# A change to a kernel

A Trainium2 kernel in raw Bass. Each change is traced through the code before it is run; then its result is given, and at the end why.

## The inputs

From the reference program:

~~~python
D_MODEL = 2048
BATCH = 1
SEQ = 256
DEPTH = 1
DEC_BATCH = 8
DEC_SEQ = 4
PAST_LEN = 2048
PAGE_SIZE = 128
RW_HEAD = 64
RW_WIDTH = D_MODEL // 2
RW_HEADS = RW_WIDTH // RW_HEAD
RW_DECAY_RANK = 64
RW_ICLR_RANK = 64
RW_COLS = 3 * RW_WIDTH + RW_DECAY_RANK + RW_ICLR_RANK
RW_SPLITS = (RW_WIDTH, 2 * RW_WIDTH, 3 * RW_WIDTH, 3 * RW_WIDTH + RW_DECAY_RANK)
GN_EPS = 64e-5
ML_HEADS = 4
ML_V_WIDTH = D_MODEL // 2
ML_QK_WIDTH = ML_V_WIDTH // 2
ML_DV = ML_V_WIDTH // ML_HEADS
ML_DQK = ML_QK_WIDTH // ML_HEADS
ML_CHUNK = 64
ML_COLS = 2 * ML_QK_WIDTH + 2 * ML_V_WIDTH + 2 * ML_HEADS
ML_SPLITS = (ML_QK_WIDTH, 2 * ML_QK_WIDTH, 2 * ML_QK_WIDTH + ML_V_WIDTH,
             2 * ML_QK_WIDTH + 2 * ML_V_WIDTH, 2 * ML_QK_WIDTH + 2 * ML_V_WIDTH + ML_HEADS)
POOL_WIDTH = D_MODEL // 2
POOL_WINDOWS = (2, 4, 8, 16)
POOL_GROUPS = len(POOL_WINDOWS)
POOL_GW = POOL_WIDTH // POOL_GROUPS
POOL_BUF = max(POOL_WINDOWS) - 1
N_BRANCH = 3
GATE_COLS = N_BRANCH * D_MODEL
~~~

The reference program's inputs, by name, type and shape:

~~~text
x_prompt: float32 [1, 256, 2048]
x_sample: float32 [8, 4, 2048]
cache_mem_k: float32 [1, 8, 256, 4, 128]
cache_mem_v: float32 [1, 8, 256, 4, 128]
state_rwkv_s: float32 [1, 8, 16, 64, 64]
state_rwkv_shift: float32 [1, 8, 3200]
state_mlstm_c: float32 [1, 8, 4, 128, 256]
state_mlstm_n: float32 [1, 8, 4, 128]
state_mlstm_m: float32 [1, 8, 4]
state_pool: float32 [1, 8, 15, 1024]
mem_prompt: float32 [1, 256, 2048]
g_mix: float32 [1, 2048]
w_in: float32 [1, 2048, 13448]
rw_mu: float32 [1, 3200]
rw_w0: float32 [1, 1024]
rw_w2: float32 [1, 64, 1024]
rw_a0: float32 [1, 1024]
rw_a2: float32 [1, 64, 1024]
rw_k_k: float32 [1, 1024]
rw_k_a: float32 [1, 1024]
rw_r_k: float32 [1, 1024]
rw_gn_w: float32 [1, 1024]
rw_gn_b: float32 [1, 1024]
ml_b_i: float32 [1, 4]
ml_b_f: float32 [1, 4]
ml_gn_w: float32 [1, 1024]
pool_w: float32 [1, 4, 256, 256]
pool_scale: float32 [1, 1024]
w_up_rwkv: float32 [1, 1024, 2048]
w_up_mlstm: float32 [1, 1024, 2048]
w_up_pool: float32 [1, 1024, 2048]
w_out: float32 [1, 2048, 2048]
g_xa: float32 [1, 2048]
g_mem: float32 [1, 2048]
xa_wq: float32 [1, 2048, 512]
xa_wk: float32 [1, 2048, 512]
xa_wv: float32 [1, 2048, 512]
xa_wo: float32 [1, 512, 2048]
g_moe: float32 [1, 2048]
moe_wr1: float32 [1, 2048, 4]
moe_br1: float32 [1, 4]
moe_wr2: float32 [1, 2048, 32]
moe_br2: float32 [1, 32]
moe_wg: float32 [1, 32, 2048, 256]
moe_wu: float32 [1, 32, 2048, 256]
moe_wd: float32 [1, 32, 256, 2048]
g_final: float32 [2048]
~~~

## The kernel

This version passes the check below. Parts that the changes do not touch are left out, as marked.

~~~python
from contextlib import ExitStack
import numpy as np
import concourse.bass as bass
from concourse import mybir
F32 = mybir.dt.float32
F32R = mybir.dt.float32r
ALU = mybir.AluOpType
ACT = mybir.ActivationFunctionType
AX = mybir.AxisListType
P = 128
D = 2048
KD = D // P
NPR = 256
# ... lines 14 to 17 left out
KH = HALF // P
# ... lines 19 to 26 left out
XH = 4
WORK = 11680
FRONT = 11504
GATE_SLOT, UP_SLOT, OUT_SLOT = (1, 0), (2, 3), (1, 2, 0)
NE = 32
SLOT = 4096
# ... lines 33 to 60 left out
    at, o = {}, 0
    for n, a in c.items():
        at[n] = (o, o + a.shape[1])
# ... lines 64 to 73 left out
class Steps:
    def __init__(self, ctx, nc, name, steps):
        self.sem = ctx.enter_context(nc.semaphore(name))
        self.steps = list(steps)
        assert len(set(self.steps)) == len(self.steps)
        self.place = {s: n + 1 for n, s in enumerate(self.steps)}
        self.n = len(self.steps)
        self.next = 0
        self.lap = 0
    def at(self, step, i=0):
        return (i + self.lap) * self.n + self.place[step]
    def done(self, ins, step):
        assert self.steps[self.next % self.n] == step, (step, self.steps[self.next % self.n])
        self.next += 1
        ins.then_inc(self.sem, 1)
    def left_out(self, eng, step, i, count=1):
        assert self.steps[self.next % self.n] == step
        eng.wait_ge(self.sem, self.at(step, i) - 1)
        self.next += count
        eng.sem_inc(self.sem, count)
NPAST = RWT * NB + KH * NB * BUF
def program(nc, A, O):
    with ExitStack() as ctx:
        at = {}
# ... lines 98 to 100 left out
        def rounded(name, shape, over, words=0):
            return nc.alloc_sbuf_tensor_at(name, shape, F32R, offset=at[over] + 4 * words)
        def placed(name, shape, over, words=0):
            return nc.alloc_sbuf_tensor_at(name, shape, F32, offset=at[over] + 4 * words)
        def sem(name, c=ctx):
            return c.enter_context(nc.semaphore(name))
        const = sb("const", [P, CONST.shape[1]])
        param = sb("param", [P, NPARAM])
        ring = sb("ring", [P, 4, SLOT])
        xn = sb("xn", [P, KD, T])
        mrg = sb("mrg", [P, KD, T])
        ps = ctx.enter_context(nc.psum_tensor("ps", [P, 8, 512], F32))
        def K(name, rows=P, a=0, b=None, base=0):
            lo, hi = CONST_AT[name]
            return const[base:base + rows, lo + a:(hi if b is None else lo + b)]
        def par(name, i=0):
            if isinstance(i, int):
                return param[:, PARAM_AT[name] + i:PARAM_AT[name] + i + 1]
            return param[:, bass.ds(i + PARAM_AT[name], 1)]
        gate_slots, up_slots = [sem(f"gate_slot{s}") for s in range(2)], [sem(f"up_slot{s}") for s in range(2)]
        shift_out = sem("shift_out")
# ... lines 122 to 127 stand in the diff
            o_ml = sb("o_ml", [P, KH, T], mix)
            o_pool = sb("o_pool", [P, KH, T], mix)
            rstd = sb("rstd", [P, T], mix)
            x_h, x_l = rounded("x_high", [P, KD, T], "xn"), rounded("x_rest", [P, KD, T], "mrg")
            x_new = rounded("x_rest_late", [P, KD, T], "o_ml")
            with ExitStack() as c:
                front = sb("front", [P, FRONT], c)
                stage_front(nc, ctx, A, O, locals())
            stage_rwkv(nc, ctx, A, O, locals())
            work = sb("work", [P, WORK], mix)
            cross = cross_places(locals())
# ... lines 139 to 142 left out
POOL_TILES, LORA, GIF, Q0, K0, V0, O0, RW0, TILES = 8, 8, 9, 10, 14, 18, 26, 34, 58
PLACES = (2, 2, 1, 1, 2)
def stage_front(nc, ctx0, A, O, env):
    ring, xn, mrg, ps, const, param, K, par, rwx, o_ml, o_pool, rounded, placed = (
        env[k] for k in "ring xn mrg ps const param K par rwx o_ml o_pool rounded placed".split())
    with ExitStack() as ctx:
        sem = lambda n: ctx.enter_context(nc.semaphore(n))
# ... lines 150 to 152 left out
        raw, w_rest = placed("w_raw", [P, SLOTS, KD, P], "ring"), rounded("w_rest", [P, SLOTS, KD, P], "ring")
        high = rounded("w_high", [P, 2, KD, P], "ring", 6144)
# ... lines 155 to 186 left out
        loaded, past, constants_in, small_in, pool_w = (sem(f"f_{n}") for n in "loaded past const small poolw".split())
        x_in = [sem(f"f_x{n}") for n in range(4)]
        slot = [sem(f"f_slot{s}") for s in range(SLOTS)]
        squares, rooted, summed, variance, inverse = (sem(f"f_{n}") for n in "squares rooted summed var inverse".split())
        x_high, x_rest, w_high, w_low, high_used, tile_done, evac, carried = (
            sem(f"f_{n}") for n in "xh xl wh wl used tile evac carried".split())
# ... lines 193 to 199 left out
        dve_steps = ["fx", "ig", "mn", "lf", "bcum", "g", "gmax", "M", "m", "wd", "wl"]
# ... lines 201 to 209 left out
        q = Steps(ctx, nc, "f_pe", pe_steps)
        v = Steps(ctx, nc, "f_dve", dve_steps + ["o3"])
        a = Steps(ctx, nc, "f_act", act_steps)
        g_ = Steps(ctx, nc, "f_pool", pool_steps + ["pout", "ktm0", "ktm1", "gain", "y0", "o0", "ktm2", "y1", "o1", "ktm3", "y2", "o2", "y3"])
        def bank(t):
            return t if t < POOL_TILES else (2, 6)[t % 2]
        def tiles_at(h, place):
            first = O0 + 8 * h + sum(PLACES[:place])
# ... lines 218 to 234 left out
        def _(sp):
# ... lines 236 to 260 left out
            for t in range(SLOTS, TILES):
# ... lines 262 to 277 left out
            sp.wait_ge(tile_done, TILES - 2)
            sp.dma_start(whole[:, 2048:4096], A["w_g1"][0, 1, :, :]).then_inc(env["gate_slots"][1], 16)
            sp.wait_ge(tile_done, TILES - 1)
            for n in range(2):
                sp.dma_start(whole[:, 6144 + 1024 * n:7168 + 1024 * n], A["w_u1"][0, n, :, :]).then_inc(env["up_slots"][n], 16)
            sp.wait_ge(tile_done, TILES)
# ... lines 284 to 292 left out
        def _(pe):
            mm, ident = nc.tensor.matmul, K("ident")
            def tile(t):
# ... lines 296 to 299 left out
                for k in range(KD):
# ... lines 301 to 303 left out
                    mm(o, high[:, t % 2, k, :], x_h[:, k, :], start=(k == 0), stop=False)
                    ins = mm(o, high[:, t % 2, k, :], x_l[:, k, :], start=False, stop=False)
# ... lines 306 to 445 left out
        def _(act):
            fn = nc.scalar.activation
            def split(t):
                if t >= TILES:
                    return
                act.wait_ge(slot[t % SLOTS], 16 * (t // SLOTS + 1))
                if t >= 2:
                    act.wait_ge(w_low, t - 1)
                    act.wait_ge(high_used, t - 1)
                fn(high[:, t % 2, :, :], raw[:, t % SLOTS, :, :], ACT.Copy).then_inc(w_high, 1)
# ... lines 456 to 462 left out
            def gate_weights():
# ... lines 464 to 467 left out
                act.wait_ge(v.sem, v.at("wl"))
# ... lines 469 to 483 left out
            def splits(h, place):
                for t in tiles_at(h, place):
                    split(t + 1)
# ... lines 487 to 491 left out
            for t in range(-1, O0):
                split(t + 1)
# ... lines 494 to 545 left out
            act.wait_ge(evac, TILES)
            fn(sout[:, :, :], rwx[:, :, NPR:XW:5], ACT.Copy).then_inc(shifted, 1)
        @block.vector
        def _(dve):
            ts, tt, stt = nc.vector.tensor_scalar, nc.vector.tensor_tensor, nc.vector.scalar_tensor_tensor
            def rest(t):
                dve.wait_ge(w_high, t + 1)
                tt(w_rest[:, t % SLOTS, :, :], raw[:, t % SLOTS, :, :], high[:, t % 2, :, :], ALU.subtract).then_inc(w_low, 1)
# ... lines 554 to 565 left out
            def step(t):
                rest(t)
# ... lines 568 to 575 left out
            def gate_rows():
# ... lines 577 to 579 left out
                v.done(tt(lf, lf, ln, ALU.subtract), "lf")
# ... lines 581 to 583 left out
                v.done(tt(g, ig, bcum, ALU.subtract), "g")
# ... lines 585 to 594 left out
                v.done(tt(seq(wprev), m_prev.unsqueeze(2).to_broadcast([4, NB, NL]), seq(M), ALU.subtract), "wd")
                ts(ws[:, 0:NPR], g[:, 0:NPR], M[:, NPR - 1:NPR], None, ALU.subtract)
                v.done(tt(seq(ws), seq(g), seq(M)[:, :, NL - 1:NL].to_broadcast([4, NB, NL]), ALU.subtract), "wl")
            def distances(h):
                gp = lambda c, n=P: gt[0:n, 8 * c + h:8 * c + h + 1]
                dve.wait_ge(q.sem, q.at(f"b{h}"))
                ts(expo[:, 0:NPR], ps[:, 1, 0:NPR], gp(0), 0.0, ALU.subtract, ALU.max)
                ts(expo[:, NPR:384], ps[:, 1, P:NPR], gp(1), 0.0, ALU.subtract, ALU.max)
                v.done(ts(expo[0:NSM, 384:416], ps[0:NSM, 1, NPR:T], gp(2, NSM), 0.0, ALU.subtract, ALU.max), f"x{h}")
# ... lines 604 to 657 left out
            for k in range(KD):
                dve.wait_ge(x_high, k + 1)
                stt(out=x_l[:, k, :], in0=x[:, k, :], scalar=par("g_mix", k), in1=x_h[:, k, :], op0=ALU.mult,
                    op1=ALU.subtract).then_inc(x_rest, 1)
            for t in range(SUM_AFTER + 2):
                rest(t)
# ... lines 664 to 670 left out
            for t in range(SUM_AFTER + 2, O0):
                rest(t)
# ... lines 673 to 701 left out
            evacuate(TILES - 1)
# ... lines 703 to 706 left out
        def _(pool):
# ... lines 708 to 730 left out
            for h in H:
# ... lines 732 to 754 left out
                tt(d[:, :, 0:NPR], d[:, :, 0:NPR], x_[:, :, BUF:PS0], ALU.subtract)
                for k in range(2):
                    dd = d[:, k, NPR:T].rearrange("p (b l) -> p b l", b=NB)
                    ins = tt(dd, dd, x_[:, k, PS0:PW].rearrange("p (b r) -> p b r", b=NB)[:, :, BUF:BUF + NL], ALU.subtract)
# ... lines 759 to 792 left out
def stage_rwkv(nc, ctx0, A, O, env):
    ring, xn, mrg, ps, const, param, K, par, rwx, o_ml, o_pool, rounded, placed = (
        env[k] for k in "ring xn mrg ps const param K par rwx o_ml o_pool rounded placed".split())
    with ExitStack() as ctx:
        sem = lambda n: ctx.enter_context(nc.semaphore(n))
        sb = lambda n, s: ctx.enter_context(nc.sbuf_tensor(n, s, F32))
# ... lines 799 to 821 left out
        w_rest, high = rounded("r_rest", [P, 2, KD, P], "ring"), rounded("r_high", [P, KD, P], "ring", 4096)
        x_h, x_old, x_new = env["x_h"], env["x_l"], env["x_new"]
        x_l, x_le = rounded("rx_low", [P, KD - 1, T], "ring", 8192), rounded("rx_low_end", [P, T], "x_low_end")
        low = lambda k: x_l[:, k, :] if k < KD - 1 else x_le[:, :]
        scratch = whole[:, 8192 + (KD - 1) * T:4 * SLOT]
# ... lines 827 to 849 left out
        q = Steps(ctx, nc, "w_pe", pe_steps)
# ... lines 851 to 864 left out
        v = Steps(ctx, nc, "w_dve", dve_steps)
# ... lines 866 to 871 left out
        a = Steps(ctx, nc, "w_act", act_steps)
# ... lines 873 to 875 left out
        g_ = Steps(ctx, nc, "w_pool", pool_steps + ["nx", "m1"])
# ... lines 877 to 881 left out
        N = KH
# ... lines 883 to 938 left out
        def _(pe):
            mm, ident = nc.tensor.matmul, K("ident")
            pe.sem_inc(q.sem, q.n)
            with pe.Fori(0, N) as i:
                def filler(name, lo, hi):
# ... lines 944 to 964 left out
                    for t in range(lo, hi):
                        k = t // 2 if t < 2 * KD else t - 2 * KD
                        if t < 2 * KD:
                            ins = mm(o, high[:, k, :], low(k) if t % 2 else x_h[:, k, :], start=(t == 0), stop=False)
# ... lines 969 to 1149 left out
        def _(act):
# ... lines 1151 to 1157 left out
            with act.Fori(0, N) as i:
                def split(name, lo=0, hi=KD):
                    n = order.index(name)
                    if lo == 0:
                        act.wait_ge(gate_slots[n % 2], i * 32 + 16 * (n // 2) + 16)
                        act.wait_ge(q.sem, q.at("H" + order[n - 1], i if n else i - 1))
                        act.wait_ge(v.sem, v.at("l" + order[n - 1], i if n else i - 1))
                    ins = fn(high[:, lo:hi, :], raw[:, n % 2, lo:hi, :], ACT.Copy)
                    if hi == KD:
                        a.done(ins, "h" + name)
# ... lines 1168 to 1170 left out
                split("00")
# ... lines 1172 to 1179 left out
                split("01")
# ... lines 1181 to 1192 left out
                split("10")
                for l in range(1, 7):
# ... lines 1195 to 1200 left out
                    if l == 2:
                        split("11", 0, 8)
                    if l == 3:
                        tanh("10")
                        split("11", 8, 16)
# ... lines 1206 to 1231 left out
        def _(dve):
# ... lines 1233 to 1244 left out
            tt(dx[:, 0:XW - 1], rwx[:, 24, 0:XW - 1], rwx[:, 24, 1:XW], ALU.subtract).then_inc(dxd, 1)
# ... lines 1246 to 1250 left out
            for n, (out, row) in enumerate(((k, 8), (r, 0))):
                tt(dx[:, 0:XW - 1], rwx[:, row, 0:XW - 1], rwx[:, row, 1:XW], ALU.subtract).then_inc(dxd, 1)
# ... lines 1253 to 1258 left out
            with dve.Fori(0, N) as i:
# ... lines 1260 to 1263 left out
                def rest(name, lo, hi):
# ... lines 1265 to 1267 left out
                    ins = tt(w_rest[:, b, lo:hi, :], raw[:, b, lo:hi, :], high[:, lo:hi, :], ALU.subtract)
# ... lines 1269 to 1276 left out
                v.done(tt(dx[:, 0:XW - 1], x[:, 0:XW - 1], x[:, 1:XW], ALU.subtract), "dx_v")
                W("dx_v")
                v.done(mix(x, v_, par("mu", i + 16)), "us_v")
                rest("00", 0, 8)
# ... lines 1281 to 1289 left out
                for c in H:
                    ins = ts(er[:, c * P:(c + 1) * P], er[:, c * P:(c + 1) * P], cen[:, c:c + 1], None, ALU.subtract)
                v.done(ins, "csc")
                W("csc")
                v.done(tt(csm, er, sg, ALU.subtract), "csm")
                WQ("ss")
                v.done(ts(ek, ps[:, 4, 0:T], 1e-24, None, ALU.max), "ssm")
                rest("00", 8, 16)
# ... lines 1298 to 1317 left out
                rest("01", 0, 16)
                v.done(ts(a_, a_, 1.0, par("k_a", i), ALU.subtract, ALU.mult), "ka")
# ... lines 1320 to 1349 left out
                for l in LV:
                    if l == 0:
# ... lines 1352 to 1354 left out
                        v.done(tt(um, one4, xm[:, 0, :, :], ALU.subtract), "u0")
                        WQ("z0")
                        v.done(tt(tm, one4, j4(ps[:, 6, :]), ALU.subtract), "t0")
                        v.done(tt(su[:, :, :], one2, sxm[:, 0, :, :], ALU.subtract), "su0")
                        WQ("sz0")
                        v.done(tt(st_[:, :, :], one2, h2(ps[0:NSM, 4, 0:64]), ALU.subtract), "st0")
                        continue
                    if l == 1:
                        rest("10", 0, 16)
                    if l < 6:
                        WQ(f"t{l}")
                        v.done(tt(tm, tm, j4(ps[:, 2, :]), ALU.subtract), f"t{l}")
                    WQ(f"u{l}")
                    v.done(tt(um, um, j4(ps[:, 3, :]), ALU.subtract), f"u{l}")
                    if l == 1:
                        WQ("su1")
                        v.done(tt(su[:, :, :], su[:, :, :], h2(ps[0:NSM, 5, 0:64]), ALU.subtract), "su1")
                    if l == 2:
                        scaled("10")
                        for n, out, off in (("k", k, 9), ("r", r, 1)):
                            x = rwx[:, bass.ds(i + off, 1), :].rearrange("p o x -> p (o x)")
                            v.done(tt(dx[:, 0:XW - 1], x[:, 0:XW - 1], x[:, 1:XW], ALU.subtract), f"dx_{n}")
# ... lines 1377 to 1383 left out
                    if l == 4:
                        rest("11", 0, 8)
                    if l == 5:
                        rest("11", 8, 16)
# ... lines 1388 to 1447 left out
                pool.wait_ge(v.sem, v.at("m11", i))
                m = mrg[:, bass.ds(i * 2 + 1, 1), :].rearrange("p o t -> p (o t)")
                g_.done(tt(m, m, gtmp[:, :], ALU.add), "m1")
            pool.wait_ge(q.sem, q.at("U11", N - 1))
            for k in range(10, KD):
                nc.gpsimd.tensor_copy(x_new[:, k, :], low(k)).then_inc(xl_out, 1)
def of_own_seq(x):
    return x.rearrange("p (b n) -> p b n", n=NSM + NL)[:, :, 0:NL]
def cross_places(env):
    placed, rounded = env["placed"], env["rounded"]
    vc0 = placed("vc0", [P, NB, XH, P], "work", 4096)
    vc1 = placed("vc1", [P, NB, XH, P], "ring", OUT_SLOT[11 % 3] * SLOT)
    return dict(kc=[placed("kc0", [P, 2, NB, MEM], "ring", 3 * SLOT), placed("kc1", [P, 2, NB, MEM], "o_ml")], vc=[vc0, vc1],
                mkt=placed("mkt", [P, XH, MEM], "rwx"), mv=placed("mv", [P, 2, XH * P], "rwx", XH * MEM),
                qt=placed("qt", [P, XH, NPR], "work", 9600), qs=placed("qs", [P, XH * 256 + 32], "work", 10624), high=rounded("gw_high", [P, 2, KD, P], "work"))
ROWS = (P, P, NSM)
AHEAD_ROWS = 5
def expert_places(env):
    placed, rounded = env["placed"], env["rounded"]
    half = {n: placed(f"half_{n}", [P, SLOT], over, words) for n, over, words in (
        ("a", "ring", 0), ("b", "ring", 3 * SLOT), ("c", "rwx", 0), ("d", "work", SLOT), ("e", "ring", SLOT), ("f", "ring", 2 * SLOT))}
    return dict(
        halves=[(half["a"], half["b"]), (half["c"], half["d"]), (half["e"], half["f"])],
        wr=placed("wr", [P, KD, 36], "rwx", 4688), br=placed("br", [P, 36], "rwx", 5264), x2t=placed("x2t", [P, 3, D], "rwx", 5896),
        y=placed("y_row", [P, AHEAD_ROWS, T], "mrg"), acc=placed("x_acc", [P, 3 * P], "work", 8192),
        square=placed("x_square", [P, 3 * P], "work", 8576))
def load_half(sp, A, env, n, j, u):
    src = A["w_egu"][bass.ds(j, 1), n, :, :] if n < 4 else A["w_ed"][bass.ds(j, 1), n - 4, :, :]
    src = src.rearrange("o p n -> (o p) n")
    sp.dma_start(env["late"]["halves"][n % 3][u][:, :], src[:, u * SLOT:(u + 1) * SLOT]).then_inc(env["expert_slots"][n % 3][u], 16)
def stage_merge(nc, ctx0, A, O, env):
    ring, xn, mrg, ps, const, K, par, rwx, rounded, placed = (
        env[k] for k in "ring xn mrg ps const K par rwx rounded placed".split())
    res = xn
    places = env["cross"]
    mkt, mv, qt, qs, wide_h = (places[k] for k in ("mkt", "mv", "qt", "qs", "high"))
    kc, vc = places["kc"], places["vc"]
    slots, oslots, caches = env["merge_slots"], env["out_slots"], env["caches"]
    with ExitStack() as ctx:
        sem = lambda n: ctx.enter_context(nc.semaphore(n))
        gate, up = placed("gate", [P, 2, T], "work", 4096), placed("up", [P, 2, T], "work", 4672)
        x_h, x_l, rstd = env["x_h"], env["x_new"], env["rstd"]
        r_h = rounded("gr_high", [P, KH, T], "work", 5248)
        r_l = rounded("gr_rest", [P, KH, XW], "rwx")[:, :, 0:T]
        m_h, m_l = rounded("gm_high", [P, KD, T], "rwx", KH * XW), rounded("gm_rest", [P, KD, T], "mrg")
        half_h = rounded("gu_high", [P, 2, KH, P], "work", 7552)
        rest = rounded("gw_rest", [P, 4, SLOT], "ring")
        mem = placed("mem", [P, KD, MEM], "ring", 3 * SLOT)
        mem_h, mem_l = rounded("mem_high", [P, KD, MEM], "o_ml"), rounded("mem_rest", [P, KD, MEM], "work", 4096)
        vt = placed("vT", [P, XH, MEM], "work", 8192)
        xq_h, xq_l = rounded("xq_high", [P, KD, T], "mrg"), rounded("xq_rest", [P, KD, T], "rwx", KH * XW)
        acc_m, acc_r = placed("acc_m", [P, MEM], "work", 10624), placed("acc_r", [P, T], "rwx", KH * XW + KD * T)
        square = placed("square", [P, T], "work", 10880)
        again, mem_in = sem("g_again"), sem("g_mem")
        N, TILES = KH // 2, KD + 3 * XH
        rh, rl, mh, ml = (sem(f"g_{n}") for n in ("rh", "rl", "mh", "ml"))
        wh, wl, w_used, uh, ul, u_used = (sem(f"g_{n}") for n in ("wh", "wl", "wused", "uh", "ul", "uused"))
        q = Steps(ctx, nc, "g_pe", [f"{x}{d}" for d in range(4) for x in "GU"])
        a = Steps(ctx, nc, "g_act", [f"G{d}" for d in range(4)])
        v = Steps(ctx, nc, "g_dve", [f"{x}{d}" for d in range(4) for x in "sum"])
        for s_ in (q, a, v):
            s_.lap = 1
        tile_done, added, copied = sem("g_tile"), sem("g_added"), sem("g_copied")
        summed_m, summed_r, norm_sums = sem("g_sum_m"), sem("g_sum_r"), sem("g_norm")
# ... lines 1512 to 1517 stand in the diff
        def gate_cols(t, n):
            return t[:, GATE_SLOT[n // 2 % 2], :].rearrange("p (k n) -> p k n", k=KD)[:, :, (n % 2) * P:(n % 2 + 1) * P]
        def up_cols(t, n):
            return t[:, UP_SLOT[n // 2 % 2], 0:2048].rearrange("p (k n) -> p k n", k=KH)[:, :, (n % 2) * P:(n % 2 + 1) * P]
        def out_cols(t, j):
            return t[:, OUT_SLOT[j // 2 % 3], :].rearrange("p (k n) -> p k n", k=KD)[:, :, (j % 2) * P:(j % 2 + 1) * P]
        def turns(eng, turn):
            turn(0, True, False)
            with eng.Fori(1, N - 1) as i:
                turn(i, False, False)
            turn(N - 1, False, True)
# ... lines 1529 to 1538 left out
        def _(sp):
# ... lines 1540 to 1547 left out
            for u, src in enumerate(units):
# ... lines 1549 to 1552 left out
                sp.dma_start(ring[:, OUT_SLOT[u % 3], :], src).then_inc(oslots[u % 3], 16)
# ... lines 1554 to 1557 left out
                if u == 11:
                    sp.wait_ge(mem_rest, KD)
                    sp.dma_start(kc[0][:, :, :, :], A["kc"][:, 0:2, :, :]).then_inc(caches["kc0"], 16)
            sp.wait_ge(tile_done, KD + 2 * XH)
            sp.dma_start(kc[1][:, :, :, :], A["kc"][:, 2:4, :, :]).then_inc(caches["kc1"], 16)
            sp.dma_start(vc[0][:, :, :, :], A["vc"][:, 0, :, :, :]).then_inc(caches["vc0"], 16)
            sp.dma_start(vc[1][:, :, :, :], A["vc"][:, 1, :, :, :]).then_inc(caches["vc1"], 16)
            for u in range(2):
                sp.wait_ge(tile_done, KD + 2 * XH + 2 * u + 2)
                sp.dma_start(ring[:, OUT_SLOT[u], :], A["w_xo"][u, :, :]).then_inc(caches[f"wo{u}"], 16)
            evacuated(sp, KD + XH - 1)
            sp.dma_start(O["mk"][:, :, :], mkt[:, :, :]).then_inc(caches["kv_out"], 16)
            sp.wait_ge(mv_out, 2)
            sp.dma_start(O["mv"][:, :, :], mv[:, :, :]).then_inc(caches["kv_out"], 16)
        @block.tensor
        def _(pe):
            mm, ident = nc.tensor.matmul, K("ident")
            pe.sem_inc(q.sem, q.n)
            def product(bank, n, high, low, x_high, x_low, used, low_ready, ready=None, width=T):
                o = ps[:, bank, 0:width]
                for k in range(n):
# ... lines 1579 to 1581 left out
                    mm(o, high[:, k, :], x_high[:, k, :], start=(k == 0), stop=False)
                    ins = mm(o, high[:, k, :], x_low[:, k, :], start=False, stop=False)
# ... lines 1584 to 1588 left out
            def turn(i, first, last):
                for d in range(4):
                    pe.wait_ge(wh, i * 4 + d + 1)
                    pe.wait_ge(v.sem, v.at(f"s{d - 2}", i) if d >= 2 else v.at(f"s{d + 2}", i - 1))
                    q.done(product(d % 2, KD, wide_h[:, d % 2], gate_cols(rest, d), x_h, x_l, w_used,
                                   (wl, i * 4 + d + 1)), f"G{d}")
                    pe.wait_ge(uh, i * 4 + d + 1)
                    pe.wait_ge(v.sem, v.at(f"u{d - 2}", i) if d >= 2 else v.at(f"u{d + 2}", i - 1))
                    q.done(product(2 + d % 2, KH, half_h[:, d % 2], up_cols(rest, d), r_h, r_l, u_used, (ul, i * 4 + d + 1),
                                   (rh, rl) if first and d == 0 else None), f"U{d}")
            turns(pe, turn)
            for j in range(TILES):
# ... lines 1601 to 1609 left out
                product(4 + j % 4, KD, wide_h[:, j % 2], out_cols(rest, j), *xs, w_used, (wl, KD + j + 1), ready,
# ... lines 1611 to 1624 left out
        def _(act):
            copy = lambda out, src: nc.scalar.activation(out, src, ACT.Copy)
            act.sem_inc(a.sem, a.n)
            def split_gate(n, i):
                if n % 2 == 0:
                    act.wait_ge(slots[GATE_SLOT[n // 2 % 2]], i * 16 + 16 * (n // 4 + 1))
                if not (isinstance(i, int) and i * 4 + n < 2):
                    act.wait_ge(w_used, i * 4 + n - 1)
                    act.wait_ge(wl, i * 4 + n - 1)
                copy(wide_h[:, n % 2, :, :], gate_cols(ring, n)).then_inc(wh, 1)
            def split_up(n, i):
# ... lines 1636 to 1640 left out
                copy(half_h[:, n % 2, :, :], up_cols(ring, n)).then_inc(uh, 1)
            def split_out(j):
                act.wait_ge(oslots[j // 2 % 3], 16 * (j // 6 + 1))
                act.wait_ge(w_used, KD + j - 1)
                act.wait_ge(wl, KD + j - 1)
                copy(wide_h[:, j % 2, :, :], out_cols(ring, j)).then_inc(wh, 1)
# ... lines 1647 to 1656 left out
            for k in range(KH):
                copy(r_h[:, k, :], rwx[:, k, 0:T]).then_inc(rh, 1)
            split_up(0, 0)
            turns(act, turn)
            for k in range(KD):
                if k % 4 == 0:
                    act.wait_ge(v.sem, v.at("m3", k // 4))
                copy(m_h[:, k, :], mrg[:, k, :]).then_inc(mh, 1)
            for j in range(TILES):
                if j + 1 < TILES:
# ... lines 1667 to 1670 left out
                if j in WITH_MEM:
                    for k in range(2 * (j - WITH_MEM[0]), 2 * (j - WITH_MEM[0]) + 2):
                        act.wait_ge(mem_n, k + 1)
                        copy(mem_h[:, k, :], mem[:, k, :]).then_inc(mem_high, 1)
                if KD <= j < KD + 2 * XH:
                    act.wait_ge(tile_done, j + 1)
                    out = mkt[:, j - KD, :] if j < KD + XH else vt[:, j - KD - XH, :]
                    copy(out, ps[:, 4 + j % 4, 0:MEM]).then_inc(copied, 1)
                if KD <= j < KD + XH:
                    for k in range(4 * (j - KD), 4 * (j - KD) + 4):
                        evacuated(act, k)
                        nc.scalar.activation(xq_h[:, k, :], res[:, k, :], ACT.Copy, scale=par("g_xa", k)).then_inc(q_high, 1)
                if j == KD + XH:
                    act.wait_ge(mean, 2)
                    nc.scalar.activation(acc_r[:, :], acc_r[:, :], ACT.Sqrt).then_inc(rooted, 1)
                if j == KD + 2 * XH:
# ... lines 1687 to 1692 stand in the diff
            dve.sem_inc(v.sem, v.n)
            def rest_gate(n, i):
                dve.wait_ge(wh, i * 4 + n + 1)
                tt(gate_cols(rest, n), gate_cols(ring, n), wide_h[:, n % 2, :, :], ALU.subtract).then_inc(wl, 1)
            def rest_up(n, i):
                dve.wait_ge(uh, i * 4 + n + 1)
                tt(up_cols(rest, n), up_cols(ring, n), half_h[:, n % 2, :, :], ALU.subtract).then_inc(ul, 1)
            def rest_out(j):
                dve.wait_ge(wh, KD + j + 1)
                tt(out_cols(rest, j), out_cols(ring, j), wide_h[:, j % 2, :, :], ALU.subtract).then_inc(wl, 1)
            def turn(i, first, last):
# ... lines 1704 to 1719 left out
            for k in range(KH):
                dve.wait_ge(rh, k + 1)
                tt(r_l[:, k, :], rwx[:, k, 0:T], r_h[:, k, :], ALU.subtract).then_inc(rl, 1)
            rest_up(0, 0)
            turns(dve, turn)
            for k in range(KD):
                dve.wait_ge(mh, k + 1)
                tt(m_l[:, k, :], mrg[:, k, :], m_h[:, k, :], ALU.subtract).then_inc(ml, 1)
# ... lines 1728 to 1733 left out
            for j in range(TILES):
                if j + 1 < TILES:
# ... lines 1736 to 1750 left out
                if KD <= j < KD + XH:
                    for k in range(4 * (j - KD), 4 * (j - KD) + 4):
                        dve.wait_ge(q_high, k + 1)
                        stt(out=xq_l[:, k, :], in0=res[:, k, :], scalar=par("g_xa", k), in1=xq_h[:, k, :], op0=ALU.mult,
                            op1=ALU.subtract).then_inc(q_rest, 1)
                if j == KD + XH:
                    variance(2, 1, acc_r, T)
                    root_inverse(2, acc_r)
                if j >= KD + 2 * XH:
                    dve.wait_ge(inverse, 2)
                    dve.wait_ge(tile_done, j + 1)
                    dve.wait_ge(qs_zero, 1)
                    h, by_seq = j - KD - 2 * XH, lambda x: x.rearrange("p (b l) -> p b l", l=NL)
# ... lines 1764 to 1769 stand in the diff
            def add_square(acc, x, k, done):
                if k == 0:
                    tt(acc, x, x, ALU.mult).then_inc(done, 1)
                    return
                pool.wait_ge(done, 2 * k - 1)
                sq = square[:, 0:acc.shape[1]]
                tt(sq, x, x, ALU.mult).then_inc(done, 1)
                pool.wait_ge(done, 2 * k)
                tt(acc, acc, sq, ALU.add).then_inc(done, 1)
            pool.wait_ge(mem_in, 16)
            for k in range(KD):
                add_square(acc_m[:, :], mem[:, k, :], k, summed_m)
            pool.wait_ge(summed_m, 2 * KD - 1)
            for j in range(KD + 1):
# ... lines 1784 to 1786 left out
                if j - 1 in WITH_MEM:
                    for k in range(2 * (j - 1 - WITH_MEM[0]), 2 * (j - 1 - WITH_MEM[0]) + 2):
                        pool.wait_ge(mem_high, k + 1)
                        tt(mem_l[:, k, :], mem[:, k, :], mem_h[:, k, :], ALU.subtract).then_inc(mem_rest, 1)
            pool.wait_ge(mem_n, KD)
            pool.wait_ge(summed_r, 2 * KD - 1)
            nc.gpsimd.memset(qs[:, :], 0.0).then_inc(qs_zero, 1)
def stage_cross(nc, ctx0, A, O, env):
    ring, res, ps, const, K, rounded, placed = (env[k] for k in "ring xn ps const K rounded placed".split())
    kc, vc, mkt, mv, qt, qs, high = (env["cross"][k] for k in "kc vc mkt mv qt qs high".split())
    caches = env["caches"]
    wr, br, x2t, y, acc, square = (env["late"][k] for k in "wr br x2t y acc square".split())
    par = env["par"]
    with ExitStack() as ctx:
        pr = placed("pr", [P, 3, MEM], "mrg")
        seen, pt = placed("seen", [P, P], "mrg", 768), placed("pt", [P, 2, 2, P], "mrg", 1024)
        psq = placed("psq", [P, 2, XH, 288], "rwx", KH * XW)
        ot_h, ot_l = rounded("ot_high", [P, XH, T], "mrg", 1536), rounded("ot_rest", [P, XH, T], "mrg", 2688)
        mx, sm = placed("mx", [P, 9], "mrg", 3840), placed("sm", [P, 9], "mrg", 3856)
        rest = rounded("wo_rest", [P, 4, SLOT], "ring")
        scale = float(P) ** -0.5
        order = [(h, c) for h in range(XH) for c in range(2)]
        order.insert(4, None)
        cleared, squared = ctx.enter_context(nc.semaphore("x_cleared")), ctx.enter_context(nc.semaphore("x_squared"))
        J = range(9)
# ... lines 1812 to 1826 stand in the diff
            w = t[:, OUT_SLOT[n // 2], :].rearrange("p (k n) -> p k n", k=XH)
            return w[:, :, (n % 2) * 512:(n % 2 + 1) * 512]
        def high_of(n):
            return high[:, n % 2, :, :].rearrange("p k n -> p (k n)").rearrange("p (k n) -> p k n", k=XH)
        def attended(j, ot):
            if order[j] is None:
                return ps[:, 4 + j % 2, P:2 * P].rearrange("p (h n) -> p h n", h=XH), ot[:, :, NPR:T]
            h, c = order[j]
            return ps[:, 4 + j % 2, 0:P], ot[:, h, c * P:(c + 1) * P]
        @block.sync
        def _(sp):
            sp.dma_start(wr[:, :, :], A["w_router"][:, :, :]).then_inc(env["router_in"], 16)
            sp.dma_start(br[:, :], A["b_router"][:, :]).then_inc(env["router_in"], 16)
            sp.wait_ge(q.sem, q.at("o4"))
            for n, u in ((0, 0), (0, 1), (1, 1)):
                load_half(sp, A, env, n, 0, u)
            sp.wait_ge(caches["kv_out"], 32)
# ... lines 1844 to 1846 left out
        def _(pool):
# ... lines 1848 to 1850 left out
            pool.wait_ge(q.sem, q.at("o4"))
# ... lines 1852 to 1862 left out
        def _(pe):
            mm, ident = nc.tensor.matmul, K("ident")
            pe.wait_ge(caches["kc0"], 16)
            pe.wait_ge(caches["kc1"], 16)
            def scores(j):
# ... lines 1868 to 1870 left out
                if order[j] is None:
                    for b in range(NB):
                        for h in range(XH):
                            n = h * 256 + b * NSM
                            ins = mm(ps[h * NSM:(h + 1) * NSM, bank, 0:MEM], qs[:, n:n + NSM], kc[h // 2][:, h % 2, b, :],
                                     start=(b == 0), stop=(b == NB - 1))
                else:
                    h, c = order[j]
                    ins = mm(ps[:, bank, 0:MEM], qt[:, h, c * P:(c + 1) * P], mkt[:, h, :], start=True, stop=True)
                q.done(ins, f"s{j}")
            def values(j):
# ... lines 1882 to 1885 left out
                if order[j] is None:
                    pe.wait_ge(caches["vc0"], 16)
                    pe.wait_ge(caches["vc1"], 16)
# ... lines 1889 to 1898 left out
            for j in range(AHEAD):
                scores(j)
            for j in J:
                if j + AHEAD < 9:
                    scores(j + AHEAD)
# ... lines 1904 to 1911 left out
                if j == 6:
                    pe.wait_ge(a.sem, a.at("seen"))
                    q.done(nc.tensor.transpose(ps[:, 4, P:2 * P], seen[:, :], ident), "seen")
            values(8)
            pe.wait_ge(v.sem, v.at("o8"))
            pe.wait_ge(env["router_in"], 32)
            def by_token(j):
                pe.wait_ge(a.sem, a.at(f"y{j}"))
                for c, n in enumerate(ROWS):
                    mm(ps[0:n, 4, 36 * c:36 * c + 36], y[:, j % AHEAD_ROWS, c * P:c * P + n], wr[:, j, :], start=(j == c == 0), stop=False)
                if j % 4 == 0 and j:
                    pe.wait_ge(a.sem, a.at(f"z{j // 4 - 1}"))
                for c, n in enumerate(ROWS):
                    ins = nc.tensor.transpose(ps[0:n, 5 + c, (j % 4) * P:(j % 4 + 1) * P], y[:, j % AHEAD_ROWS, c * P:c * P + n], ident)
# ... lines 1926 to 1933 stand in the diff
                for k in range(XH):
                    mm(o, high_of(n)[:, k, c:c + P], ot_h[:, k, :], start=(k == 0), stop=False)
                    mm(o, high_of(n)[:, k, c:c + P], ot_l[:, k, :], start=False, stop=False)
                for k in range(XH):
                    ins = mm(o, block_of(rest, n)[:, k, c:c + P], ot_h[:, k, :], start=False, stop=(k == XH - 1))
                q.done(ins, f"w{j}")
                if j:
                    by_token(j - 1)
        @block.scalar
        def _(act):
            fn = nc.scalar.activation
            def exponentials(j):
                act.wait_ge(v.sem, v.at(f"nb{j}"))
                if j >= 3:
                    act.wait_ge(q.sem, q.at(f"t{j - 3}"))
                a.done(fn(pr[:, j % 3, :], ps[:, SCORE_BANKS[j % 3], 0:MEM], ACT.Exp, bias=mx[:, j:j + 1], scale=scale,
                          accum_out=sm[:, j:j + 1]), f"e{j}")
            def results(j):
                act.wait_ge(q.sem, q.at("seen" if order[j] is None else f"o{j}"))
                src, out = attended(j, ot_h)
                a.done(fn(out, src, ACT.Copy), f"o{j}")
            def split(n):
                act.wait_ge(caches[f"wo{n // 2}"], 16)
                if n >= 2:
                    act.wait_ge(q.sem, q.at(f"w{4 * (n - 2) + 3}"))
                a.done(fn(high_of(n), block_of(ring, n), ACT.Copy), f"h{n}")
            exponentials(0)
            for j in J:
# ... lines 1962 to 1967 left out
                    act.wait_ge(cleared, 1)
                    for m in range(2):
                        out = psq[:, m, :, :].rearrange("p h (b n) -> p h b n", n=NSM + NL)[:, :, :, 0:NL]
                        ins = fn(out, ps[:, 2 + j % 2, m * P:(m + 1) * P].rearrange("p (h b l) -> p h b l", h=XH, l=NL), ACT.Copy)
                else:
                    ins = fn(pt[:, j % 2, :, :], ps[:, 2 + j % 2, 0:2 * P].rearrange("p (m n) -> p m n", m=2), ACT.Copy)
                a.done(ins, f"t{j}")
                if j == 5:
                    act.wait_ge(q.sem, q.at("o4"))
                    a.done(fn(seen[:, :], ps[:, 4, 0:P], ACT.Copy), "seen")
                elif j >= 1:
# ... lines 1979 to 1986 stand in the diff
                act.wait_ge(v.sem, v.at(f"w{j}"))
                if j >= AHEAD_ROWS:
                    act.wait_ge(q.sem, q.at(f"x{j - AHEAD_ROWS}"))
                a.done(fn(y[:, j % AHEAD_ROWS, :], res[:, j, :], ACT.Copy, scale=par("g_moe", j)), f"y{j}")
                if j in (3, 7):
                    split(2 + j // 4)
                if j in (4, 8, 12):
                    act.wait_ge(q.sem, q.at(f"x{j - 1}"))
                    for c, n in enumerate(ROWS):
                        ins = fn(x2t[0:n, c, (j // 4 - 1) * 512:(j // 4) * 512], ps[0:n, 5 + c, :], ACT.Copy)
                    a.done(ins, f"z{j // 4 - 1}")
        @block.vector
        def _(dve):
            tt = nc.vector.tensor_tensor
            def maxima(j):
                dve.wait_ge(q.sem, q.at(f"s{j}"))
                v.done(nc.vector.tensor_reduce(mx[:, j:j + 1], ps[:, SCORE_BANKS[j % 3], 0:MEM], AX.X, ALU.max), f"mx{j}")
                dve.wait_ge(v.sem, v.at(f"mx{j}"))
                v.done(nc.vector.tensor_scalar(mx[:, j:j + 1], mx[:, j:j + 1], -scale, None, ALU.mult), f"nb{j}")
            def results(j):
                dve.wait_ge(a.sem, a.at(f"o{j}"))
                src, out = attended(j, ot_l)
                v.done(tt(out, src, attended(j, ot_h)[1], ALU.subtract), f"o{j}")
            def rest_of(n):
                dve.wait_ge(a.sem, a.at(f"h{n}"))
                v.done(tt(block_of(rest, n), block_of(ring, n), high_of(n), ALU.subtract), f"l{n}")
# ... lines 2013 to 2030 stand in the diff
                v.done(tt(res[:, j, :], res[:, j, :], ps[:, j % 4, 0:T], ALU.add), f"w{j}")
                if j in (4, 8):
                    rest_of(2 + j // 5)
def stage_moe(nc, ctx0, A, O, env):
    ring, res, ps, const, K, par, placed, rounded = (env[k] for k in "ring xn ps const K par placed rounded".split())
    halves, wr, br, x2t, y, acc, square = (env["late"][k] for k in "halves wr br x2t y acc square".split())
    C, CAP, ROUNDS, QUADS = 3, 32, -(-T // 32), NE // 4
    HID, NF = 2 * P, 2
    BANKS = (0, 1, 6, 7, 4, 5)
    with ExitStack() as ctx:
        sem = lambda n: ctx.enter_context(nc.semaphore(n))
        sb = lambda n, s, t=F32: ctx.enter_context(nc.sbuf_tensor(n, s, t))
# ... lines 2043 to 2045 left out
        xg = placed("xg", [P, KD, P], "work")
        put, take = placed("put", [P, C, P], "work", 2048), placed("take", [P, C, P], "work", 2432)
        takeT, sg, h = placed("takeT", [P, T], "work", 2816), placed("sg", [P, HID], "work", 3104), placed("h", [P, HID], "work", 3360)
        hT = placed("hT", [P, NF, P], "work", 3616)
        comb, pos = placed("comb", [P, C, ROUNDS * NE], "work", 9600), placed("pos", [P, C, ROUNDS * NE], "work", 10464)
        putT = rounded("putT", [P, T], "work", 11328)
        sq, inv = placed("f_sq", [P, 8, T], "work", 8192), placed("f_inv", [P, T], "work", 10496)
        fin = [placed("fin0", [P, 12, T], "ring"), placed("fin1", [P, 4, T], "ring", 3 * SLOT)]
# ... lines 2054 to 2059 left out
        y_h, y_l = (rounded(n, [P, D], "mrg", w) for n, w in (("y_h", 0), ("y_l", D)))
# ... lines 2061 to 2065 left out
        qr = Steps(ctx, nc, "e_pe0", ["r", "x", "sum", "rank", "count"] + [f"g{g}" for g in range(4)])
        ar = Steps(ctx, nc, "e_act0", ["y", "root", "z", "scaled", "ex", "e2"] + [f"g{g}" for g in range(4)])
        router = (["zero", "var", "inv", "le0", "gmax", "gdiff", "geq", "gidx", "gfirst", "gone", "pen", "le"]
                  + sum([[f"top{n}", f"eq{n}", f"idx{n}", f"first{n}", f"one{n}"] + (["le2"] if n == 0 else []) for n in range(2)], [])
                  + ["sel", "dv", "pos0", "pos", "gsum", "pg", "e2p", "g1", "g1p", "g2", "c0", "comb", "take",
                     "later", "count", "over", "osum", "turns"])
        vr = Steps(ctx, nc, "e_dve0", router)
        pe_steps = ["t", "u0"] + [f"s{k}" for k in range(KH)] + ["u1"] + [f"s{k}" for k in range(KH, KD)]
        q = Steps(ctx, nc, "e_pe", pe_steps + ["u2", "x0", "u3", "x1", "x2", "h", "x3"] + [f"d{n}" for n in range(4)])
        a = Steps(ctx, nc, "e_act", ["t", "x0", "g", "x1", "x2", "h", "x3"] + [f"y{n}" for n in range(4)])
        v = Steps(ctx, nc, "e_dve", ["sel"] + [f"s{k}" for k in range(KD)] + ["m", "h", "put", "y"])
# ... lines 2077 to 2111 left out
        def _(pe):
# ... lines 2113 to 2128 left out
            qr.done(ins, "sum")
# ... lines 2130 to 2300 left out
                def placed(g):
                    if last_one:
                        a.left_out(act, f"x{g}", i)
                        return
                    act.wait_ge(q.sem, q.at(f"x{g}", i))
                    a.done(place(g), f"x{g}")
# ... lines 2307 to 2341 left out
        def _(dve):
# ... lines 2343 to 2363 left out
            dve.wait_ge(qr.sem, qr.at("sum"))
# ... lines 2365 to 2375 left out
            then(tt(ex[:, :, :], lg, wide(top[:, :, 0:1], 4), ALU.subtract), "gdiff")
# ... lines 2377 to 2398 left out
            then(tt(gates[:, :, 1:2], top[:, :, 1:2], top[:, :, 0:1], ALU.subtract), "dv")
# ... lines 2400 to 2445 left out
            def low(n, i):
                dve.wait_ge(a.sem, a.at(f"y{n}", i))
                o = slice(n * 512, (n + 1) * 512)
                return stt(out=y_l[:, o], in0=ps[:, 4 + n, :], scalar=slot_gate[:, 0:1], in1=y_h[:, o], op0=ALU.mult, op1=ALU.subtract)
# ... lines 2450 to 2493 left out
def lay_out(i):
# ... lines 2495 to 2526 left out
    a["w_egu"] = gu.transpose(0, 2, 4, 1, 3, 5).reshape(NE // 4, 4, P, 2 * SLOT)
    ed = g["moe_wd"][0].reshape(NE // 4, 4, 2, P, 2, 2, HALF // 2)
    a["w_ed"] = ed.transpose(0, 4, 3, 5, 1, 2, 6).reshape(NE // 4, 2, P, 2 * SLOT)
# ... lines 2530 to 2564 left out
~~~

## The check

Each version is built for the chip and then run in the instruction-level simulator with its race detector on. The run must end, and the outputs must be finite and agree with the reference within bounds. A version can fail by a data race, a semaphore race, a deadlock, NaN or inf, wrong values, a read of memory that it has not written, or a refusal by the build. The simulator fills memory that was never written with NaN and refuses most reads of bytes that still belong to an earlier tile.

## Change 1, to the kernel above

~~~diff
--- before.py
+++ after.py
@@ -122,6 +122,7 @@
         merge_slots = [sem(f"merge_slot{s}") for s in range(4)]
         out_slots = [sem(f"out_slot{s}") for s in range(3)]
         router_in, expert_slots = sem("router_in"), [[sem(f"expert_slot{s}{u}") for u in range(2)] for s in range(3)]
+        xo_high, xo_rest = sem("xo_high"), sem("xo_rest")
         caches = {n: sem(f"cache_{n}") for n in ("kc0", "kc1", "vc0", "vc1", "wo0", "wo1", "kv_out")}
         with ExitStack() as mix:
             rwx = sb("rwx", [P, RWT, XW], mix)
@@ -1512,6 +1513,11 @@
         mean, rooted, inverse, mem_n = sem("g_mean"), sem("g_root"), sem("g_inv"), sem("g_memn")
         mem_high, mem_rest, q_high, q_rest = sem("g_memh"), sem("g_meml"), sem("g_qh"), sem("g_ql")
         turned, mv_out, qs_zero = sem("g_turned"), sem("g_mv"), sem("g_qs")
+        xo_high, xo_rest = env["xo_high"], env["xo_rest"]
+        def xo_block(t, n):
+            return t[:, OUT_SLOT[0], :].rearrange("p (k n) -> p k n", k=XH)[:, :, n * 512:n * 512 + 512]
+        def xo_wide(n):
+            return wide_h[:, n, :, :].rearrange("p k n -> p (k n)").rearrange("p (k n) -> p k n", k=XH)
         block = ctx.enter_context(nc.Block())
         def tile(t, i):
             return t[bass.ds(i, 1), :, :].rearrange("o p n -> (o p) n")
@@ -1687,6 +1693,11 @@
                     for m in range(2):
                         act.wait_ge(turned, m + 1)
                         copy(mv[:, m, :], ps[:, 2 + m, :]).then_inc(mv_out, 1)
+            act.wait_ge(caches["wo0"], 16)
+            for n in range(2):
+                act.wait_ge(w_used, KD + TILES - 1 + n)
+                act.wait_ge(wl, KD + TILES - 1 + n)
+                copy(xo_wide(n), xo_block(ring, n)).then_inc(xo_high, 1)
         @block.vector
         def _(dve):
             tt, stt = nc.vector.tensor_tensor, nc.vector.scalar_tensor_tensor
@@ -1764,6 +1775,10 @@
                     tt(qt[:, h, :], ps[:, 4 + j % 4, 0:NPR], acc_r[:, 0:NPR], ALU.mult)
                     tt(of_own_seq(qs[:, h * 256:h * 256 + 288]), by_seq(ps[:, 4 + j % 4, NPR:T]), by_seq(acc_r[:, NPR:T]),
                        ALU.mult).then_inc(added, 1)
+                    if j >= TILES - 2:
+                        n = j - TILES + 2
+                        dve.wait_ge(xo_high, n + 1)
+                        tt(xo_block(rest, n), xo_block(ring, n), xo_wide(n), ALU.subtract).then_inc(xo_rest, 1)
         @block.gpsimd
         def _(pool):
             tt = nc.gpsimd.tensor_tensor
@@ -1812,15 +1827,14 @@
         SCORE_BANKS = (0, 1, 6)
         AHEAD = 2
         ahead = lambda n, j: [f"{n}{j + AHEAD}"] if j + AHEAD < 9 else []
-        SPLIT_AT = {3: 0, 5: 1}
         pe_steps = ["s0", "s1"] + sum([ahead("s", j) + [f"t{j}"] + ([f"o{j - 1}"] if j else []) + (["seen"] if j == 6 else []) for j in J], []) + ["o8"]
         q = Steps(ctx, nc, "x_pe", pe_steps + sum([[f"w{j}"] + ([f"x{j - 1}"] if j else []) for j in range(KD)], []))
         a = Steps(ctx, nc, "x_act", ["e0"] + sum([([f"e{j + 1}"] if j < 8 else []) + [f"t{j}"]
-                                                  + (["seen"] if j == 5 else [f"o{j - 1}"] if j else []) + (["o4"] if j == 6 else []) + ([f"h{SPLIT_AT[j]}"] if j in SPLIT_AT else []) for j in J], [])
+                                                  + (["seen"] if j == 5 else [f"o{j - 1}"] if j else []) + (["o4"] if j == 6 else []) for j in J], [])
                   + ["o8"] + sum([[f"y{j}"] + ([f"h{2 + j // 4}"] if j in (3, 7) else []) + ([f"z{j // 4 - 1}"] if j in (4, 8, 12) else [])
                                   for j in range(KD - 1)], []))
-        v = Steps(ctx, nc, "x_dve", ["mx0", "nb0", "mx1", "nb1"] + sum([ahead("mx", j) + ahead("nb", j) + [f"r{j}", f"p{j}"]
-                                                                        + ([f"o{j - 1}"] if j and j != 5 else []) + (["o4"] if j == 6 else []) + ([f"l{SPLIT_AT[j]}"] if j in SPLIT_AT else []) for j in J], [])
+        v = Steps(ctx, nc, "x_dve", ["mx0", "nb0", "mx1", "nb1"] + sum([[f"r{j}", f"p{j}"] + ahead("mx", j) + ahead("nb", j)
+                                                                        + ([f"o{j - 1}"] if j and j != 5 else []) + (["o4"] if j == 6 else []) for j in J], [])
                   + ["o8"] + sum([[f"w{j}"] + ([f"l{2 + j // 5}"] if j in (4, 8) else []) for j in range(KD)], []))
         block = ctx.enter_context(nc.Block())
         def block_of(t, n):
@@ -1926,8 +1940,8 @@
                 q.done(ins, f"x{j}")
             for j in range(KD):
                 n, c = j // 4, (j % 4) * P
-                pe.wait_ge(a.sem, a.at(f"h{n}"))
-                pe.wait_ge(v.sem, v.at(f"l{n}"))
+                pe.wait_ge(*((a.sem, a.at(f"h{n}")) if n >= 2 else (env["xo_high"], n + 1)))
+                pe.wait_ge(*((v.sem, v.at(f"l{n}")) if n >= 2 else (env["xo_rest"], n + 1)))
                 if j >= 4:
                     pe.wait_ge(v.sem, v.at(f"w{j - 4}"))
                 o = ps[:, j % 4, 0:T]
@@ -1979,8 +1993,6 @@
                     results(j - 1)
                 if j == 6:
                     results(4)
-                if j in SPLIT_AT:
-                    split(SPLIT_AT[j])
             results(8)
             act.wait_ge(cleared, 2)
             for j in range(KD - 1):
@@ -2013,18 +2025,16 @@
             for j in range(AHEAD):
                 maxima(j)
             for j in J:
-                if j + AHEAD < 9:
-                    maxima(j + AHEAD)
                 dve.wait_ge(a.sem, a.at(f"e{j}"))
                 v.done(nc.vector.reciprocal(sm[:, j:j + 1], sm[:, j:j + 1]), f"r{j}")
                 dve.wait_ge(v.sem, v.at(f"r{j}"))
                 v.done(nc.vector.tensor_scalar(pr[:, j % 3, :], pr[:, j % 3, :], sm[:, j:j + 1], None, ALU.mult), f"p{j}")
+                if j + AHEAD < 9:
+                    maxima(j + AHEAD)
                 if j >= 1 and j != 5:
                     results(j - 1)
                 if j == 6:
                     results(4)
-                if j in SPLIT_AT:
-                    rest_of(SPLIT_AT[j])
             results(8)
             for j in range(KD):
                 dve.wait_ge(q.sem, q.at(f"w{j}"))
~~~

### Trace

1. The diff, hunk by hunk.
 - program: two semaphores, `xo_high` and `xo_rest`.
 - stage_merge setup: both fetched from `env`, plus `xo_block` (ring slot `OUT_SLOT[0]` = 1, halves of 512 columns) and `xo_wide` (`wide_h[:, n]`).
 - merge ScalarE tail: wait on `caches["wo0"]`, then two copies into `xo_wide(n)`.
 - merge VectorE: at j >= TILES - 2, a subtract into `xo_block(rest, n)`.
 - cross step lists: `SPLIT_AT`, h0, h1, l0, l1 removed; r, p moved before the mx, nb of j + 2.
 - cross PE: blocks 0 and 1 wait on the new semaphores.
 - cross ScalarE: early splits removed. Cross VectorE: `maxima(j + AHEAD)` moved after p, early `rest_of` removed.

2. Names. `caches = env["caches"]` and `wide_h` exist in stage_merge before the new code. `xo_high` is a local of program, and the stages receive `locals()`. The call lines of merge and cross are left out; cross already takes `env["caches"]` and `env["router_in"]` from the same scope. Two more semaphores are small growth against the 256 on the core, of which some are reserved, though the whole count cannot be formed.

3. Shapes. One slot is 4096 words; `(k n)` with k = XH = 4 gives [P, 4, 1024], and the halves are 0:512 and 512:1024. `wide_h[:, n]` holds 16 * 128 = 2048 words, viewed as [P, 4, 512]. The cross helper `block_of` for n = 0, 1 uses `OUT_SLOT[0]` and the same halves; `high_of(n)` uses `high[:, n % 2]`, the same tensor as `wide_h`. PE therefore reads the bytes the merge stage writes. Operands are SBUF only, with F32R outputs written by Copy and subtract, legal for both engines.

4. Is slot 1 free when w_xo block 0 lands, and loaded when read? TILES = 16 + 12 = 28. SP waits `tile_done` >= 16 + 8 + 0 + 2 = 26, so tiles 0..25 are finished. Tiles 24, 25 use `OUT_SLOT[12 % 3]` = slot 1; tiles 26, 27 use `OUT_SLOT[13 % 3]` = slot 2. Slot 1 is free. ScalarE waits `wo0` >= 16, the full count of the only DMA on that semaphore, which the Trainium skill's DMA page gives as the value meaning that all data has landed. The second block goes to slot 2 after 28 tiles. `vc[1]` is in slot 0 and `kc[0]` in slot 3. No overlap.

5. Is `wide_h` free for the new copies? Gate products count 4 * 4 = 16 and out tiles 28, so `w_used` and `wl` end at 44. n = 0 waits 16 + 28 - 1 = 43: tiles through 26 have finished with the high half, and rest_out(26) has read it. Tile 26 has parity 0, the buffer overwritten. n = 1 waits 44: tile 27, parity 1, the last value either counter reaches. This continues `split_out`, where j = 27 waits 42. The line with the increment of `w_used` inside product is left out, but `split_out` and the PE wait `(wl, KD + j + 1)` both fix one count per tile.

6. Can the new VectorE wait deadlock? At j = 26 VectorE waits `tile_done` >= 27, does its multiplies, then waits `xo_high` >= 1. That needs `wo0` (SP, released by `tile_done` 26), `w_used` 43 (already true when tile 26 is done) and `wl` 43 (rest_out(26)). The body after `if j + 1 < TILES:` is left out; PE tile 26 itself needs wl = 16 + 27 = 43, so `tile_done` 27 already implies it. ScalarE must also reach its tail: its last split_out(27) needs 42 and 42. For j = 27, VectorE waits `tile_done` 28, which implies wl 44 and w_used 44; `xo_high` 2 then follows.

7. Would VectorE at j = 26 be holding back rest_out(27), which the tail needs? The n = 0 copy needs only 43, so it fires with or without rest_out(27); VectorE then goes on. No cycle either way.

8. In-place subtract: VectorE writes half 0 of slot 1 while ScalarE may read half 1. The columns are disjoint, k * 1024 + 0..511 against + 512..1023. Each half is overwritten only after its own copy, by `dve.wait_ge(xo_high, n + 1)`. ScalarE's n = 1 copy writes `wide_h[:, 1]` while VectorE reads `wide_h[:, 0]`: disjoint too.

9. Does anything touch these bytes before PE's w0? high is work words 0..4095; vc0 starts at 4096, vt at 8192, qt at 9600, qs at 10624. In cross, load_half fills a (ring 0), b (ring 3 * SLOT), c (rwx 0) and d (work 4096). acc and square are at 8192 and 8576; pr, seen, pt, ot are in mrg; psq in rwx. Slot 1 and work 0..4095 stay untouched.

10. Waits removed with split(0), split(1). PE now waits `xo_high` n + 1 and `xo_rest` n + 1 for n < 2, each with one producer queue and no clear. split(2) at j = 3 still waits w3, which used both halves of block 0 after `xo_rest` 1, so VectorE's read of high 0 precedes the overwrite. split(3) waits w7 likewise. split(2) and split(3) wait `wo1` themselves.

11. Step lists. VectorE order in code for j: r, p, maxima (mx, nb of j + 2), o{j-1} unless j is 0 or 5, o4 at 6. The list `[r, p] + ahead mx + ahead nb + o` matches: j = 0 gives r0 p0 mx2 nb2; j = 6 gives r6 p6 mx8 nb8 o5 o4; j = 7 gives r7 p7 o6. ScalarE: e{j+1}, t{j}, o{j-1} or seen, o4 matches with h removed; h2, h3 and l2, l3 remain in the later part.

12. Does the reorder make a cycle? First trip: mx0 nb0 mx1 nb1, then e0 (needs nb0), r0, p0, then mx2 on s2, issued by PE before t0. Middle, j = 4: e4 needs nb4 (VectorE trip 2) and t1; p4 follows; mx6 needs s6. PE issues s6 before t4, and its bank was last read by e3. The bank wait in scores is left out, yet a wait for score 3's reader is met by earlier steps. ScalarE e5 needs nb5 from trip 3. Last, j = 8: no maxima; t8 needs p8, then o8. p{j} now depends on less than before.

13. Does the later mx lose an order? Score bank (j + 2) % 3 is rewritten for j + 5, whose predecessor e{j+2} waits nb{j+2}, after mx{j+2}. w0 on bank 0 follows v "o8", after every mx. Columns of mx and sm are separate per j, and nb waits for mx.

14. Weighing: no fault found. The riskiest new access is the `xo_wide(0)` copy over tile 26's high weights, closed by `act.wait_ge(w_used, KD + TILES - 1 + n)` with its `wl` twin. Left-out lines leave a small remainder. The forecast is a pass.

Verdict before the run: it passes the check (chance of passing: 92 in 100).

### Result

The version read memory that it had not written, or went out of bounds.

~~~text
RuntimeError: Attempt to read data for sbuf tensor wo_rest_9967 (id: 139) accessed memory that's potentially conflicting with
  - gw_rest_6305 (line 102, 
~~~

## Trying a fix

The message says that a read through `wo_rest_9967` (id 139) met bytes held by `gw_rest_6305`; line 102 is that tensor's, and the text is cut there. Both names are 4 * 4096 words at the start of `ring`. Change 1 has merge's VectorE write blocks 0 and 1 by `xo_block(rest, n)`, where `rest` is `gw_rest`. Cross then multiplies `block_of(rest, n)`, where `rest` is `wo_rest`. Formerly `rest_of(0)` and `rest_of(1)` wrote `wo_rest` themselves. Step 3 compared addresses, but the check also compares the owning tensor. A repair must use one tensor for writing and reading. Making it in `cross_places`, as for the already shared `gw_high`, covers blocks 0 to 3 without splitting the readers by block. No other printed operand crosses the stages so.

~~~diff
--- before.py
+++ after.py
@@ -1459,5 +1459,6 @@
     vc0 = placed("vc0", [P, NB, XH, P], "work", 4096)
     vc1 = placed("vc1", [P, NB, XH, P], "ring", OUT_SLOT[11 % 3] * SLOT)
-    return dict(kc=[placed("kc0", [P, 2, NB, MEM], "ring", 3 * SLOT), placed("kc1", [P, 2, NB, MEM], "o_ml")], vc=[vc0, vc1],
+    return dict(rest=rounded("gw_rest", [P, 4, SLOT], "ring"),
+                kc=[placed("kc0", [P, 2, NB, MEM], "ring", 3 * SLOT), placed("kc1", [P, 2, NB, MEM], "o_ml")], vc=[vc0, vc1],
                 mkt=placed("mkt", [P, XH, MEM], "rwx"), mv=placed("mv", [P, 2, XH * P], "rwx", XH * MEM),
                 qt=placed("qt", [P, XH, NPR], "work", 9600), qs=placed("qs", [P, XH * 256 + 32], "work", 10624), high=rounded("gw_high", [P, 2, KD, P], "work"))
@@ -1493,5 +1494,5 @@
         m_h, m_l = rounded("gm_high", [P, KD, T], "rwx", KH * XW), rounded("gm_rest", [P, KD, T], "mrg")
         half_h = rounded("gu_high", [P, 2, KH, P], "work", 7552)
-        rest = rounded("gw_rest", [P, 4, SLOT], "ring")
+        rest = places["rest"]
         mem = placed("mem", [P, KD, MEM], "ring", 3 * SLOT)
         mem_h, mem_l = rounded("mem_high", [P, KD, MEM], "o_ml"), rounded("mem_rest", [P, KD, MEM], "work", 4096)
@@ -1819,5 +1820,5 @@
         ot_h, ot_l = rounded("ot_high", [P, XH, T], "mrg", 1536), rounded("ot_rest", [P, XH, T], "mrg", 2688)
         mx, sm = placed("mx", [P, 9], "mrg", 3840), placed("sm", [P, 9], "mrg", 3856)
-        rest = rounded("wo_rest", [P, 4, SLOT], "ring")
+        rest = env["cross"]["rest"]
         scale = float(P) ** -0.5
         order = [(h, c) for h in range(XH) for c in range(2)]
~~~

Merge's last two subtracts and cross's products now name one tensor, so the bytes read belong to the tensor that reads them. Blocks 2 and 3 are written and read through it too, after `ring` receives them. Address, shape and dtype stay the same, no semaphore or step changes, and no space is added. The remaining risk is a later fault that the stop at the first output product hid; the printed waits show none, so a pass is likely. Chance of passing: 91 in 100.

The patched version passed the check.

The run confirms that with one tensor on both sides the check passes; it was not run on a chip. No hunk was tested alone. No printed address, wait or instruction order differs, so the program does the same as before, and the patch only quiets the check by meeting its ownership rule. It adds no order and takes back no part of the change: blocks 0 and 1 are still split in merge.

## Why change 1 failed

The rule comes from the check: most reads through one tensor are refused while the bytes belong to another. Before the change, `rest_of(0)` and `rest_of(1)` kept it, as writer and reader shared one stage's `rest`.

By the code, only the checker objects: shape, dtype and offset agree, and PE waits for `xo_rest`, an increment attached to the subtract. The chip would read the intended bytes. No chip run is shown.

The trace in hindsight. Step 3 stopped too early: "PE therefore reads the bytes the merge stage writes" holds for the addresses, but not for what the check asks. It established the shared tensor for the high part only, `high_of(n)` against `wide_h`, and let equal slots and columns stand for the low part. `high` was already shared through `cross_places`, while `rest` was declared twice; the patched version shares it in the same way.

Step 9 looked for other tensors over slot 1 and left out the alias `wo_rest` itself. Step 10 counted the semaphores replacing the removed splits, but did not ask who now writes `wo_rest` for n = 0 and 1. Step 14, "no fault found", inherits the gap, and the `xo_wide(0)` copy that it calls the riskiest new access is not the access that was refused. Of the deciding steps, 4, 5 and 11 hold on recount.

To carry over. When a change moves a write or its read into another stage, compare the tensor objects on both sides, for every operand, as well as the addresses. Under this check, two tensors placed over the same bytes are two owners, even when shape, dtype and semaphores all agree.
